# mLSTM weight rows broadcast through a DRAM scratch tile, with retuned schedule costs

A Trainium2 kernel in Tile, reviewed for correctness before it was run.

## The reference

~~~python
import jax, jax.numpy as jnp
from jax import lax
import numpy as np
D_MODEL = 1024
BATCH = 1
SEQ = 256
DEPTH = 2
N_MIXERS = 2
ALPHA = (2 * DEPTH) ** 0.25
BETA = (8 * DEPTH) ** -0.25
LN_EPS = 1e-5
N_A = (DEPTH + 1) // 2
N_B = DEPTH // 2
D_FF = 2816
ML_HEADS = 4
ML_DQK = D_MODEL // (2 * ML_HEADS)
ML_DV = D_MODEL // ML_HEADS
ML_QK = ML_HEADS * ML_DQK
ML_PROJ = 2 * ML_QK + 2 * D_MODEL + 4 * ML_HEADS
CHUNK = 64
HEAD_DIM = 64
N_Q_HEADS = D_MODEL // HEAD_DIM
N_KV_HEADS = 4
GROUP = N_Q_HEADS // N_KV_HEADS
WINDOW = 128
BLOCK = 128
AT_PROJ = (N_Q_HEADS + 2 * N_KV_HEADS) * HEAD_DIM
MASK_VALUE = -1e30
kernel_name = "hybrid_mlstm_swa_macaron_deepnorm"
def layer_norm(x, g, b):
    xf = x.astype(jnp.float32)
    mu = jnp.mean(xf, axis=-1, keepdims=True)
    var = jnp.mean(jnp.square(xf - mu), axis=-1, keepdims=True)
    return ((xf - mu) * lax.rsqrt(var + LN_EPS) * g + b).astype(x.dtype)
def swiglu(x, w_in, w_out):
    gu = x @ w_in
    g, u = gu[..., :D_FF], gu[..., D_FF:]
    return (jax.nn.silu(g) * u) @ w_out
def mlstm_chunkwise(q, k, v, i_pre, f_pre):
    B, H, S, dk = q.shape
    dv = v.shape[-1]
    nc = S // CHUNK
    q = q.astype(jnp.float32).reshape(B, H, nc, CHUNK, dk)
    k = k.astype(jnp.float32).reshape(B, H, nc, CHUNK, dk)
    v = v.astype(jnp.float32).reshape(B, H, nc, CHUNK, dv)
    logf = jax.nn.log_sigmoid(f_pre.astype(jnp.float32)).reshape(B, H, nc, CHUNK)
    ig = i_pre.astype(jnp.float32).reshape(B, H, nc, CHUNK)
    g = jnp.cumsum(logf, axis=-1)
    G = g[..., -1]
    w_end = G[..., None] - g + ig
    a = jnp.max(w_end, axis=-1)
    e_end = jnp.exp(w_end - a[..., None])
    K_c = jnp.einsum('bhcl,bhclv,bhclk->bhcvk', e_end, v, k)
    N_c = jnp.einsum('bhcl,bhclk->bhck', e_end, k)
    def step(carry, inp):
        C, n, m = carry
        Gc, ac, Kc, Nc = inp
        m_new = jnp.maximum(Gc + m, ac)
        sp = jnp.exp(Gc + m - m_new)
        sc = jnp.exp(ac - m_new)
        C_new = sp[..., None, None] * C + sc[..., None, None] * Kc
        n_new = sp[..., None] * n + sc[..., None] * Nc
        return (C_new, n_new, m_new), (C, n, m)
    init = (jnp.zeros((B, H, dv, dk), jnp.float32), jnp.zeros((B, H, dk), jnp.float32),
            jnp.zeros((B, H), jnp.float32))
    xs = (jnp.moveaxis(G, 2, 0), jnp.moveaxis(a, 2, 0), jnp.moveaxis(K_c, 2, 0), jnp.moveaxis(N_c, 2, 0))
    _, (C0, n0, m0) = lax.scan(step, init, xs)
    C0 = jnp.moveaxis(C0, 0, 2)
    n0 = jnp.moveaxis(n0, 0, 2)
    m0 = jnp.moveaxis(m0, 0, 2)
    tril = jnp.tril(jnp.ones((CHUNK, CHUNK), dtype=bool))
    dmat = g[..., :, None] - g[..., None, :] + ig[..., None, :]
    dmat = jnp.where(tril, dmat, MASK_VALUE)
    inter_log = g + m0[..., None]
    m_out = jnp.maximum(inter_log, jnp.max(dmat, axis=-1))
    wts = jnp.exp(dmat - m_out[..., None])
    s_inter = jnp.exp(inter_log - m_out)
    s_qk = jnp.einsum('bhcjd,bhcsd->bhcjs', q, k) * wts
    num = jnp.einsum('bhcjs,bhcsv->bhcjv', s_qk, v) + s_inter[..., None] * jnp.einsum('bhcvd,bhcjd->bhcjv', C0, q)
    den = jnp.sum(s_qk, axis=-1) + s_inter * jnp.einsum('bhcd,bhcjd->bhcj', n0, q)
    den = jnp.maximum(jnp.abs(den), jnp.exp(-m_out))
    h = num / den[..., None]
    return h.reshape(B, H, S, dv)
def mlstm_mixer(x, w_in, gate_b, norm_g, w_out):
    B, S, _ = x.shape
    p = x @ w_in
    q = p[..., :ML_QK].reshape(B, S, ML_HEADS, ML_DQK).transpose(0, 2, 1, 3)
    k = p[..., ML_QK:2 * ML_QK].reshape(B, S, ML_HEADS, ML_DQK).transpose(0, 2, 1, 3) * (ML_DQK ** -0.5)
    v = p[..., 2 * ML_QK:2 * ML_QK + D_MODEL].reshape(B, S, ML_HEADS, ML_DV).transpose(0, 2, 1, 3)
    o = p[..., 2 * ML_QK + D_MODEL:2 * ML_QK + 2 * D_MODEL]
    gates = (p[..., 2 * ML_QK + 2 * D_MODEL:] + gate_b).reshape(B, S, 4, ML_HEADS).transpose(2, 0, 3, 1)
    h_f = mlstm_chunkwise(q, k, v, gates[0], gates[1])
    flip = lambda a: jnp.flip(a, axis=2)
    h_b = flip(mlstm_chunkwise(flip(q), flip(k), flip(v), flip(gates[2]), flip(gates[3])))
    h = h_f + h_b
    mu = jnp.mean(h, axis=-1, keepdims=True)
    var = jnp.mean(jnp.square(h - mu), axis=-1, keepdims=True)
    h = (h - mu) * lax.rsqrt(var + LN_EPS)
    h = h.transpose(0, 2, 1, 3).reshape(B, S, D_MODEL) * norm_g
    out = jax.nn.sigmoid(o.astype(jnp.float32)) * h
    return out.astype(x.dtype) @ w_out
def alibi_slopes():
    return jnp.exp2(-8.0 * jnp.arange(1, N_Q_HEADS + 1, dtype=jnp.float32) / N_Q_HEADS)
def window_attention(x, w_in, sink, w_out):
    B, S, _ = x.shape
    nb = S // BLOCK
    p = x @ w_in
    nq = N_Q_HEADS * HEAD_DIM
    nk = N_KV_HEADS * HEAD_DIM
    q = p[..., :nq].reshape(B, nb, BLOCK, N_KV_HEADS, GROUP, HEAD_DIM)
    k = p[..., nq:nq + nk].reshape(B, S, N_KV_HEADS, HEAD_DIM)
    v = p[..., nq + nk:].reshape(B, S, N_KV_HEADS, HEAD_DIM)
    pad = ((0, 0), (BLOCK, BLOCK), (0, 0), (0, 0))
    kp = jnp.pad(k, pad).reshape(B, nb + 2, BLOCK, N_KV_HEADS, HEAD_DIM)
    vp = jnp.pad(v, pad).reshape(B, nb + 2, BLOCK, N_KV_HEADS, HEAD_DIM)
    kw = jnp.concatenate([kp[:, :-2], kp[:, 1:-1], kp[:, 2:]], axis=2)
    vw = jnp.concatenate([vp[:, :-2], vp[:, 1:-1], vp[:, 2:]], axis=2)
    s = jnp.einsum('bnqkgd,bnskd->bnkgqs', q, kw).astype(jnp.float32) * (HEAD_DIM ** -0.5)
    qi = jnp.arange(BLOCK)[:, None]
    kj = jnp.arange(3 * BLOCK)[None, :]
    rel = qi - kj + BLOCK
    dist = jnp.abs(rel).astype(jnp.float32)
    key_pos = jnp.arange(nb)[:, None] * BLOCK - BLOCK + jnp.arange(3 * BLOCK)[None, :]
    valid = (jnp.abs(rel) <= WINDOW)[None] & ((key_pos >= 0) & (key_pos < S))[:, None, :]
    slopes = alibi_slopes().reshape(N_KV_HEADS, GROUP)
    s = s - slopes[:, :, None, None] * dist
    s = jnp.where(valid[None, :, None, None], s, MASK_VALUE)
    sink_l = sink.astype(jnp.float32).reshape(N_KV_HEADS, GROUP)[None, None, :, :, None, None]
    m = jnp.maximum(jnp.max(s, axis=-1, keepdims=True), sink_l)
    pe = jnp.exp(s - m)
    attn = pe / (jnp.sum(pe, axis=-1, keepdims=True) + jnp.exp(sink_l - m))
    o = jnp.einsum('bnkgqs,bnskd->bnqkgd', attn, vw.astype(jnp.float32)).reshape(B, S, nq)
    return o.astype(x.dtype) @ w_out
def setup_inputs(seed: int = 0) -> dict:
    key = jax.random.key(seed)
    ks = jax.random.split(key, 16)
    nrm = jax.random.normal
    x = nrm(ks[0], (BATCH, SEQ, D_MODEL), jnp.float32)
    ffn_w_in = nrm(ks[1], (DEPTH, 2, D_MODEL, 2 * D_FF), jnp.float32) * D_MODEL ** -0.5
    ffn_w_out = nrm(ks[2], (DEPTH, 2, D_FF, D_MODEL), jnp.float32) * (D_FF ** -0.5 * BETA)
    ln_g = 1.0 + 0.02 * nrm(ks[3], (DEPTH, 3, D_MODEL), jnp.float32)
    ln_b = 0.02 * nrm(ks[4], (DEPTH, 3, D_MODEL), jnp.float32)
    ml_w_in = nrm(ks[5], (N_A, D_MODEL, ML_PROJ), jnp.float32) * D_MODEL ** -0.5
    ml_w_in = ml_w_in.at[..., 2 * ML_QK:2 * ML_QK + D_MODEL].multiply(BETA)
    f_off = jnp.linspace(3.0, 6.0, ML_HEADS, dtype=jnp.float32)
    zero = jnp.zeros((ML_HEADS,), jnp.float32)
    gate_off = jnp.stack([zero, f_off, zero, f_off])
    ml_gate_b = (0.1 * nrm(ks[6], (N_A, 4, ML_HEADS), jnp.float32) + gate_off).reshape(N_A, 4 * ML_HEADS)
    ml_norm_g = 1.0 + 0.02 * nrm(ks[7], (N_A, D_MODEL), jnp.float32)
    ml_w_out = nrm(ks[8], (N_A, D_MODEL, D_MODEL), jnp.float32) * (D_MODEL ** -0.5 * BETA)
    at_w_in = nrm(ks[9], (N_B, D_MODEL, AT_PROJ), jnp.float32) * D_MODEL ** -0.5
    at_w_in = at_w_in.at[..., (N_Q_HEADS + N_KV_HEADS) * HEAD_DIM:].multiply(BETA)
    at_sink = 0.5 * nrm(ks[10], (N_B, N_Q_HEADS), jnp.float32)
    at_w_out = nrm(ks[11], (N_B, D_MODEL, D_MODEL), jnp.float32) * (D_MODEL ** -0.5 * BETA)
    return {"x": x, "ffn_w_in": ffn_w_in, "ffn_w_out": ffn_w_out, "ln_g": ln_g, "ln_b": ln_b,
            "ml_w_in": ml_w_in, "ml_gate_b": ml_gate_b, "ml_norm_g": ml_norm_g, "ml_w_out": ml_w_out,
            "at_w_in": at_w_in, "at_sink": at_sink, "at_w_out": at_w_out}
def reference(x, ffn_w_in, ffn_w_out, ln_g, ln_b, ml_w_in, ml_gate_b, ml_norm_g, ml_w_out,
              at_w_in, at_sink, at_w_out):
    for l in range(DEPTH):
        x = layer_norm(ALPHA * x + 0.5 * swiglu(x, ffn_w_in[l, 0], ffn_w_out[l, 0]), ln_g[l, 0], ln_b[l, 0])
        j = l // N_MIXERS
        if l % N_MIXERS == 0:
            y = mlstm_mixer(x, ml_w_in[j], ml_gate_b[j], ml_norm_g[j], ml_w_out[j])
        else:
            y = window_attention(x, at_w_in[j], at_sink[j], at_w_out[j])
        x = layer_norm(ALPHA * x + y, ln_g[l, 1], ln_b[l, 1])
        x = layer_norm(ALPHA * x + 0.5 * swiglu(x, ffn_w_in[l, 1], ffn_w_out[l, 1]), ln_g[l, 2], ln_b[l, 2])
    return x
_drawn_inputs = setup_inputs
def setup_inputs(seed=0):
    import zlib
    import numpy as np
    out = dict(_drawn_inputs(seed))
    spreads = {}
    factors = {'ml_norm_g': 27.101, 'at_sink': 22.947}
    for name, (base, spread) in spreads.items():
        noise = np.random.default_rng([zlib.crc32(name.encode()), seed]).standard_normal(out[name].shape)
        drawn = base * np.exp(spread * noise) if base else spread * noise
        out[name] = __import__('jax').numpy.asarray(drawn.astype(out[name].dtype))
    for name, factor in factors.items():
        out[name] = (out[name] * factor).astype(out[name].dtype)
    return out
~~~

## The kernel before

This version passed the check below.

Parts that the change does not touch are left out, as marked.

~~~python
from collections import deque
from contextlib import ExitStack
from functools import lru_cache
import numpy as np
import concourse.bass as bass
import concourse.tile as tile
from concourse import mybir
from concourse._compat import with_exitstack
F32 = mybir.dt.float32
FR = mybir.dt.float32r
BF = mybir.dt.bfloat16
AF = mybir.ActivationFunctionType
OP = mybir.AluOpType
AX = mybir.AxisListType
STAGES = 6
D = 1024
S = 256
DEPTH = 2
ALPHA = (2 * DEPTH) ** 0.25
LN_EPS = 1e-5
F = 2816
UNITS = F // 256
SEVENS = {0: 4, 2: 5, 3: 5, 5: 5}
SUMS = {(1, 0): "01", (2, 0): "23", (5, 0): "23"}
A = slice(None)
HOMES = {
# ... lines 27 to 33 left out
    "bank": (2048, 8),
    "const": (1 << 20, 1 << 20),
}
PEND = [6, 4, 6, 6, 6]
XP = [4, 0, 1, 2]
HEADS = ('q*2 qturn q*4 P0 S0 P1 q*1 E0 N0 q*1 S1 q*2 E1 q*4 N1 q*2 T00 P2 P3 S2 q*6 T01 q*2 E2 q*5 '
         'V0 T10 q*1 S3 E3 T11 q*5 N2 q*1 V1 N3 q*1 P4 S4 T20 q*1 T21 E4 q*3 y0*2 T30 V2 q*1 N4 P5 '
         'S5 T31 y0*1 q*1 E5 q*5 T40 V3 y0*1 P6 S6 E6 N6 T41 y0*1 N5 y0*1 V4 T50 P7 T51 S7 E7 y0*2 '
         'N7 V5 y1*1 T60 T61 y0*2 V6 y1*1 T70 y1*1 T71 y1*2 V7 y0*1 y1*1 y0*3')
OWN = [(5, 0), (6, 0), (7, 0)]
MIXES = ('P1*2 u*4 P2*2 p u*2 x1 u*6 x3 g x2 u*4 x4 S1*2 S2*2 S4*2 S3*2 q*8 c q*5 A22*2 q*3 w*1 '
         'q*16 w*1 q*4 H0 q*4 H1 q*8 w*1 M0 q*16 w*1 M1 H2 sig u*3 H3 u*3 M2 u*1 M3 u*9')
FIRST = "T1 P1*2 d P2*2 S1*2 S2*2 S4 d*2 S3*2 S4 A22*2 T0"
FULL = "P1*2 d T1 P2*2 S1*2 S2*2 d S3*2 d S4*2 A22*2 d T0"
SHUT = "T1 P1*2 d P2 d P2 S1*2 S2*2 d S3*2 S4*2 A22*2 T0"
OPEN = "a*1 P1*2 a*3 p P2*2 x1 b*1 x2 S1 b*1 S1 S2 x3 x4 b*1 S2 S4 b*1 S4 t S3*2 d A22*2 T0"
ISSUE = 600.0
LANDING = 2200.0
LOADING = 1400.0
FEW = {"few": 9500.0}
SWITCH = 8000.0
SHARED = ("partition_broadcast", "affine_select", "tensor_scalar", "tensor_tensor")
ADDING = 5500.0
QUEUED = 6000.0
RING = {"SP": (2000.0, 1250.0), "POOL": (2900.0, 1150.0)}
SPARE = {"SP": 300.0, "POOL": 1500.0}
PACKET = {4096: 162.0, 2048: 88.0, 1024: 48.6}
SUMMED = 170.0
HELD = 13
PRESSING = 800.0
EARLY = 60000.0
SEEDING = 3000.0
RAMP = [3550.0, 4250.0, 5750.0, 6500.0, 8000.0, 9050.0, 9750.0, 10400.0, 11750.0]
WARMED, BEGIN = 5400.0, 720.0
@lru_cache(None)
def numbered(shape):
    return np.arange(int(np.prod(shape))).reshape(shape)
def regrouped(a, pattern, sizes):
    left, right = (s.replace("(", " ( ").replace(")", " ) ").split() for s in pattern.split("->"))
    def groups(tokens):
        out, open_ = [], None
        for t in tokens:
            if t == "(":
                open_ = []
            elif t == ")":
                out.append(open_)
                open_ = None
            elif open_ is not None:
                open_.append(t)
            else:
# ... lines 84 to 96 left out
class Room:
    def __init__(self, book, name, shape, dtype, kind):
        self.name, self.shape, self.dtype, self.kind = name, tuple(shape), dtype, kind
        self.n = int(np.prod(shape[1:]))
        assert (2 if dtype is BF else 4) * self.n <= HOMES[kind][0], (name, shape, kind)
        self.writer = np.full((4, self.n), -1)
        self.pe = np.full((4, self.n), -1)
        self.readers = []
        self.steps = []
        self.first = self.last = None
        self.slot = self.real = None
        self.left = 0
        self.until = 0.0
        self.nth = None
        self.onto = False
class View:
    def __init__(self, room, at, ops, dtype):
        self.room, self.at, self.ops, self.dtype = room, at, ops, dtype
    @property
    def shape(self):
        return self.at.shape
    def then(self, at, name, *args, dtype=None, **kw):
        return View(self.room, at, self.ops + ((name, args, kw),), dtype or self.dtype)
    def __getitem__(self, i):
        return self.then(self.at[i], "__getitem__", i)
    def rearrange(self, pattern, **sizes):
        return self.then(regrouped(self.at, pattern, sizes), "rearrange", pattern, **sizes)
    def bitcast(self, dtype):
        return self.then(self.at, "bitcast", dtype, dtype=dtype)
    def to_broadcast(self, shape):
        return self.then(np.broadcast_to(self.at, shape), "to_broadcast", shape)
    def place(self):
        n = self.room.n
        if self.room.kind == "bank":
            return [0], np.array([0])
        parts = self.at[(A,) + (0,) * (self.at.ndim - 1)] // n
        return sorted({int(p) // 32 for p in parts}), np.unique(self.at[0] % n)
    def real(self):
        r = self.room.real
        for name, args, kw in self.ops:
            r = getattr(r, name)(*args, **kw)
        return r
class Rings:
    def __init__(self):
        self.jobs = {"SP": [], "POOL": []}
        self.at = {"SP": 0, "POOL": 0}
        self.got = {"SP": 0, "POOL": 0}
        self.held, self.t, self.turn = deque(), 0.0, "SP"
        self.left = {}
    def run(self, until):
        if until is None:
            c = Rings()
            c.jobs, c.at, c.got = self.jobs, dict(self.at), dict(self.got)
            c.held, c.t, c.turn, c.left = deque(self.held), self.t, self.turn, dict(self.left)
            done = {}
        else:
            c, done = self, None
        while True:
            while len(c.held) < HELD:
                ready = [q for q in ("SP", "POOL") if c.at[q] < len(c.jobs[q]) and c.jobs[q][c.at[q]][0] <= c.t]
                if not ready:
# ... lines 158 to 160 left out
                _, n, each, step = c.jobs[q][c.at[q]]
                c.held.append((each, step, q))
                c.got[q] += 1
                if c.got[q] == n:
                    c.at[q], c.got[q] = c.at[q] + 1, 0
            if not c.held:
                nxt = [c.jobs[q][c.at[q]][0] for q in ("SP", "POOL") if c.at[q] < len(c.jobs[q])]
                if not nxt or until is not None and min(nxt) > until:
                    return done
                c.t = max(c.t, min(nxt))
                continue
            each, step, q = c.held[0]
            if until is not None and c.t + each > until:
                return done
            c.held.popleft()
            c.t += each
            c.left[step] -= 1
            if not c.left[step]:
                del c.left[step]
                if done is not None:
                    done[step] = c.t + RING[q][1]
    def add(self, s, extra=0.0):
# ... lines 183 to 193 left out
class Step:
    def __init__(self, n, engine, name, args, kw, outs, ins):
# ... lines 196 to 198 left out
        self.table = None
        self.start = self.end = None
    def hogs(self):
        wide = [v for v in self.args[1:] if isinstance(v, View) and int(np.prod(v.shape[1:])) > 8]
        return self.engine == "DVE" and len(wide) > 1 and all(v.room.kind != "bank" for v in wide)
    def library(self):
        return {"partition_broadcast": "B", "affine_select": "", "dma_start": ""}.get(self.name, "A")
class Queue:
    def __init__(self, book, engine):
# ... lines 208 to 210 left out
SILU, EXPS, SIGMOID = "silu", "exps", "sigmoid"
TABLE = {AF.Silu: SILU, AF.Exp: EXPS, AF.Ln: EXPS, AF.Sigmoid: SIGMOID}
class Book:
    def __init__(self, nc, pools):
        self.nc, self.pools = nc, pools
        self.steps, self.rooms = [], {kind: [] for kind in HOMES}
        self.tensor, self.vector, self.scalar = Queue(self, "PE"), Queue(self, "DVE"), Queue(self, "ACT")
        self.gpsimd, self.sync = Queue(self, "POOL"), Queue(self, "SP")
        self.loaded, self.table_users, self.narrow = None, [], False
    def tile(self, name, shape, kind, dtype=F32):
        room = Room(self, name, shape, dtype, kind)
        return View(room, numbered(room.shape), (), dtype)
    def note(self, engine, name, args, kw):
        views = [x for x in [*args, *kw.values()] if isinstance(x, View)]
# ... lines 225 to 227 left out
        if name == "tensor_tensor_reduce":
            outs.append(args[-1])
        ins = [v for v in views if not any(v is o for o in outs)]
        s = Step(len(self.steps), engine, name, args, kw, outs, ins)
        self.steps.append(s)
        for v in views:
            if v.room not in s.rooms:
                s.rooms.append(v.room)
        for r in s.rooms:
            if r.kind == "const":
                continue
            if r.first is None:
                r.onto = r.kind == "bank" and engine != "PE"
                r.first, r.nth = s.n, len(self.rooms[r.kind])
# ... lines 242 to 245 left out
        for v in ins:
            r, (q, i) = v.room, v.place()
            for p in q:
                s.deps.update(r.writer[p, i].tolist())
        for v in [v for v in outs if any(v is x for x in args[1:])]:
            q, i = v.place()
            for p in q:
                s.deps.update(v.room.writer[p, i].tolist())
        s.read = set(s.deps)
        for v in outs:
            r, (q, i) = v.room, v.place()
            inside = np.zeros(r.n, bool)
            inside[i] = True
# ... lines 259 to 262 left out
            for other, q_, i_ in r.readers:
                if other is s:
                    continue
                if set(q_) & set(q) and inside[i_].any():
# ... lines 267 to 274 left out
        for v in ins:
            r, (q, i) = v.room, v.place()
            if engine == "PE":
                for p in q:
# ... lines 279 to 290 left out
        self.cost(s)
        s.needs = s.takes
        return s
    def cost(self, s):
        size = lambda v: int(np.prod(v.shape[1:]))
        n = max([size(v) for v in s.outs + s.ins], default=0)
        if s.engine == "PE":
            n = size(s.outs[0])
            s.takes, s.later = (109.0 if s.name == "transpose" else n / 2.4 + (14.3 if n == 512 else 13.3)), 200.0
            narrow = s.name == "matmul" and s.args[1].shape[0] == 64
            if narrow:
                s.takes = 58.5
            if narrow != self.narrow:
                s.takes, self.narrow = s.takes + (255.0 if narrow else 230.0), narrow
        elif s.name == "dma_start":
            s.takes = {"SP": ISSUE, "ACT": 480.0, "POOL": 1250.0}[s.engine]
            s.later = 0.0
        elif s.engine == "DVE":
            psum = any(v.room.kind == "bank" for v in s.ins)
            s.takes, s.later = (n + 71) / 0.96, 120.0
            if s.name == "scalar_tensor_tensor":
                s.takes += 55.0
                if "accum_out" in s.kw:
                    s.takes += 30.0
            if s.name == "tensor_add" and s.outs[0].shape[0] == 64:
                s.takes += 30.0
            if s.name == "tensor_tensor_scan":
                s.takes = 710.0
            if s.name == "tensor_tensor_reduce":
                s.takes = 405.0
            if s.name == "bn_stats":
                s.takes = 728.0 if n == 512 else 335.0
            if s.name == "bn_aggr":
                s.takes = 244.0 if n > 6 else 115.0
        elif s.engine == "ACT":
            psum = any(v.room.kind == "bank" for v in s.ins)
            s.takes, s.later = (n * 0.86 + 44.0 if psum else n * 0.83 + 97.0), 125.0
            if s.name.startswith("preload"):
                s.takes = 1450.0
            if any(isinstance(s.kw.get(k), View) for k in ("bias", "scale")):
                s.takes += 95.0
            if "accum_out" in s.kw:
                s.takes, s.later = s.takes + 93.0, 215.0
        else:
            s.later = 80.0
            s.takes = {"tensor_tensor": 490.0, "partition_broadcast": 500.0, "iota": 600.0,
                       "affine_select": 410.0}.get(s.name, n * 0.93 + 100.0)
            if s.name == "tensor_tensor" and n > 1:
                s.takes = 700.0
            if s.name == "tensor_scalar":
                s.takes = 460.0 if n > 64 else 200.0
    def seen(self, s):
        return s.end + s.later
    def order(self):
        steps = self.steps
# ... lines 346 to 351 left out
    def latest(self):
        steps = self.steps
        extra = [[] for _ in steps]
        for kind, rooms in self.rooms.items():
            held, free = [], HOMES[kind][1]
            for r in rooms:
                if free:
                    free -= 1
                else:
                    held.sort(key=lambda x: x.last)
                    old = held.pop(0)
                    assert old.last < r.first, ("no room", kind, r.name, [x.name for x in held])
                    for s in old.steps:
                        extra[s.n].append(r.first)
                held.append(r)
        t = 0.0
        for s in steps:
            if s.engine == "PE":
                s.due = t
                t += s.takes
        for s in reversed(steps):
            if s.engine == "PE":
                continue
            after = s.later + s.takes
            if s.name == "dma_start":
                after += ADDING + LANDING if s.kw.get("accum_op") is not None else FEW[s.outs[0].room.name] if s.engine == "POOL" else LANDING + LOADING
            s.due = min([steps[d].due for d in [*s.succ, *extra[s.n]]], default=t + 5000.0) - after
    def sequence(self):
# ... lines 380 to 400 left out
        free = {e: BEGIN for e in todo}
        library, held = "A", None
        dma = late = 0.0
        loads = 0
# ... lines 405 to 410 left out
        def homes(s, now):
            need = {}
            for r in s.rooms:
                if r.slot is None:
                    need.setdefault(r.kind, []).append(r)
            t = now
# ... lines 417 to 430 left out
        while len(given) < len(steps):
            best = None
            for e, list_ in todo.items():
# ... lines 434 to 440 left out
                for n in cands:
                    s = steps[n]
                    t = max(free[e], from_(n))
                    if e == "SP":
                        t = max(t, dma - QUEUED)
                    if e == "POOL" and "accum_op" not in s.kw and s.name != "partition_broadcast":
                        t = max(t, s.due - EARLY)
                    if e == "POOL" and s.library() not in ("", library):
# ... lines 449 to 451 left out
                    t = homes(s, t)
                    if t is not None:
                        times.append((t, s.due, n))
                if not times:
                    continue
                now = min(times)[0]
                open_ = [x for x in times if x[0] <= now + 1.0]
                pick = min(open_, key=lambda x: x[1])
                if e in ("DVE", "ACT", "POOL"):
                    pick = self.wait_for(times, open_, pick, now, late)
                if best is None or pick[0] < best[0]:
                    best = (*pick, e)
            assert best is not None, "stuck"
            t, _, n, e = best
            s = steps[n]
            if e == "POOL" and s.name in SHARED and hog[0] <= t < hog[1]:
                s.takes += hog[1] - t
            if e == "PE" and t < WARMED:
                s.takes *= 1.9
            s.start, s.end = t, t + s.takes
            if s.hogs():
                hog = (t, s.end)
                if held is not None and held.start < s.end and t < held.end:
                    more = s.end - max(t, held.start)
                    held.end, held.lands = held.end + more, held.lands + more
                    free["POOL"] += more
                    for d in held.succ:
                        ready[d] = max(ready[d], held.lands)
            s.lands = s.end + s.later
            if s.name == "dma_start":
                if e == "POOL" and s.kw.get("accum_op") is None:
                    s.lands = s.end + FEW[s.outs[0].room.name]
                elif loads < len(RAMP):
                    dma = s.lands = RAMP[loads]
                    rings.t = dma - RING[e][1]
                    loads += 1
                else:
                    for n_, t_ in rings.add(s).items():
                        steps[n_].lands = t_ + SPARE[steps[n_].engine]
                        if steps[n_].engine == "SP":
                            dma = max(dma, t_) if n_ == n else dma
                    loads += 1
            free[e] = s.end
            if e == "POOL":
                library = s.library() or library
                held = s if s.name in SHARED else None
            if e == "PE":
                at += 1
# ... lines 500 to 503 left out
            for r in s.rooms:
                if r.kind == "const":
                    continue
                st = state[r.kind]
                if r.slot is None:
                    full = lambda x: r.kind == "bank" and written[x[1]].all()
                    here = [x for x in st["free"] if full(x)] if r.onto else st["free"]
                    got = min(here, key=lambda x: (max(x[0], t), full(x), x))
                    st["free"].remove(got)
                    r.slot = got[1]
                    st["open"][r.nth] = False
                    st["seq"][:r.nth] += 1
                r.left -= 1
                r.until = max(r.until, s.lands)
                if not r.left:
                    st["free"].append((r.until, r.slot))
                    st["seq"][:r.nth] -= 1
            if e == "PE":
                out = s.outs[0]
                inside = np.unique(out.at[0] % out.room.n)
                if s.name == "transpose" or s.kw["start"]:
                    written[out.room.slot] = False
                else:
                    assert written[out.room.slot][inside].all(), out.room.name
                written[out.room.slot][inside] = True
            for d in s.succ:
                waiting[d] -= 1
                if s.name != "dma_start":
                    same = steps[d].engine == e
                    ready[d] = max(ready[d], s.lands if not same else s.end + 100.0 if n in steps[d].read and e in ("DVE", "ACT") else s.end)
                if not waiting[d] and steps[d].engine != "PE":
                    list_ = todo[steps[d].engine]
# ... lines 536 to 540 left out
    def wait_for(self, times, open_, pick, now, late):
        steps = self.steps
        takes = steps[pick[2]].takes
        for u in sorted(times, key=lambda x: x[1]):
            if u[1] >= pick[1]:
                break
            if now + 1.0 < u[0] < now + takes - 50.0 and now + takes > u[1] + late - PRESSING and (
                    pick[1] + late > u[0] + steps[u[2]].takes + takes):
                fits = [x for x in open_ if now + steps[x[2]].takes <= u[0] + 60.0]
                return min(fits, key=lambda x: x[1]) if fits else u
        return pick
    def emit(self):
        nc = self.nc
        engines = {"PE": nc.tensor, "DVE": nc.vector, "ACT": nc.scalar, "POOL": nc.gpsimd, "SP": nc.sync}
        real = lambda x: x.real() if isinstance(x, View) else x
        for s in self.order():
            for r in s.rooms:
                if r.real is None:
                    pool = self.pools[{"bank": 1, "small": 2, "temp": 2}.get(r.kind, 0)]
                    r.real = pool.tile(list(r.shape), r.dtype, name=r.name, tag=f"{r.kind}{r.slot}", bufs=1)
            getattr(engines[s.engine], s.name)(*[real(x) for x in s.args], **{k: real(x) for k, x in s.kw.items()})
@with_exitstack
def trunk_kernel(ctx: ExitStack, tc: tile.TileContext, x, ffn_w_in, ffn_w_out, ln_g, ln_b, ml_w_in, ml_gate_b,
                 ml_norm_g, ml_w_out, at_w_in, at_sink, at_w_out, out):
    consts = ctx.enter_context(tc.tile_pool(name="consts", bufs=1))
    rooms = ctx.enter_context(tc.tile_pool(name="rooms", bufs=1))
    smalls = ctx.enter_context(tc.tile_pool(name="smalls", bufs=1))
    banks = ctx.enter_context(tc.tile_pool(name="banks", bufs=1, space=bass.MemoryType.PSUM))
    ctx.enter_context(tc.manual_schedule())
    nc = Book(tc.nc, (rooms, banks, smalls))
    stages = [("ffn", 0, 0, 0), ("mlstm", 0, 0, 1), ("ffn", 0, 1, 2),
              ("ffn", 1, 0, 0), ("attn", 1, 0, 1), ("ffn", 1, 1, 2)][:STAGES]
    def const(name, shape, dtype=F32):
        t = consts.tile(list(shape), dtype, name=name)
        v = nc.tile(name, shape, "const", dtype)
        v.room.real = t
        v.room.slot = 0
        return v
    def tok(t):
        return slice(t * 128, (t + 1) * 128)
    def pair(p, *idx):
        return p[0][idx], p[1][idx]
    def bank(shape=(128, 512), name="pw"):
        return nc.tile(name, shape, "bank")
    def temp(name, n=512, dtype=F32):
        return nc.tile(name, (128, n), "temp", dtype)
    def small(name, shape):
        return nc.tile(name, shape, "small")
    def both(name, shape, kind="big"):
        return tuple(nc.tile(name + e, shape, kind, FR) for e in ("_hi", "_lo"))
    def word(src, k, name="raw"):
        t = nc.tile(name, (128, D), "big")
        if isinstance(src, list):
            for j, one in enumerate(src):
                nc.sync.dma_start(t.rearrange("p (k f) -> p k f", k=k)[:, j].rearrange("p (m f) -> p m f", m=one.shape[1]), one)
        else:
            nc.sync.dma_start(t.rearrange("p (k f) -> p k f", k=k), src)
        return t, k
    def split(w, scale=None, halves=False):
        raw, k = w
        hi, lo = nc.tile("w_hi", (128, D), "hi", FR), nc.tile("w_lo", (128, D), "lo", FR)
        for s_ in (slice(0, 512), slice(512, D)) if halves else (A,):
            if scale is None:
                nc.scalar.copy(hi[:, s_], raw[:, s_])
                nc.vector.tensor_sub(lo[:, s_], raw[:, s_], hi[:, s_].bitcast(F32))
# ... lines 606 to 616 left out
    def beside(w, r0, c0, c1):
        return split(word([bass.AP(tensor=w.tensor, offset=w[r0 + 128 * k:r0 + 128 * k + 1, c0:c0 + 1].offset,
                                   ap=[[w.ap[0][0], 128], [c1 - c0, 2], [1, 256]]) for k in range(2)], 2))
    def rows(w, c, scale=None):
# ... lines 621 to 632 left out
    def split_evac(dst, src, scale=None, high=None):
        if scale is None:
            (high or nc.scalar.copy)(dst[0], src)
            nc.vector.tensor_sub(dst[1], src, dst[0].bitcast(F32))
        else:
            nc.scalar.activation(dst[0], src, AF.Copy, scale=scale)
            nc.vector.scalar_tensor_tensor(dst[1], src, scale, dst[0].bitcast(F32), op0=OP.mult, op1=OP.subtract)
    xt = [const(f"x{t}", [128, D]) for t in range(2)]
    xT = tuple(const("xT" + e, [128, 8, S], FR) for e in ("_hi", "_lo"))
    ident = const("ident", [128, 128])
    few = const("few", [128, 192])
    gw = few[:, 0:128].rearrange("p (k g) -> p k g", k=8)
    gcol, sink, neg_sink = few[:, 128:136], few[:, 136:152], few[:, 152:168]
    mhalf, gbias = few[:, 168:170], few[:, 170:171]
    def load_x(t, h):
        s_ = slice(h * 512, h * 512 + 512)
        nc.sync.dma_start(xt[t][:, s_], x[0, t * 128:(t + 1) * 128, s_])
    load_x(0, 0)
    zero = nc.tile("zero", [128, 256], "temp", FR)
    nc.vector.memset(zero.bitcast(F32), 0.0)
    nc.scalar.preload_act_table(AF.Silu)
    ji = nc.tile("ji", [128, 128], "temp", mybir.dt.int32)
# ... lines 655 to 657 left out
    def small_loads():
# ... lines 659 to 661 left out
        for g in range(4):
            r = 32 * (g % 2) + 4 * (g // 2)
            nc.gpsimd.dma_start(gbias[r:r + 4], ml_gate_b[0, 4 * g:4 * g + 4].rearrange("(p o) -> p o", o=1))
        nc.gpsimd.dma_start(sink, bass.AP(tensor=at_sink.tensor, offset=at_sink.offset, ap=[[0, 128], [1, 16]]))
        nc.gpsimd.tensor_scalar(neg_sink, sink, -1.0, None, op0=OP.mult)
    turned = {}
# ... lines 668 to 678 left out
    def load_ln(l, n):
        t = []
        for name, w in (("g", ln_g), ("b", ln_b)):
            a = nc.tile("ln_" + name, [128, D], "big")
            src = w[l, n]
            nc.sync.dma_start(a, bass.AP(tensor=src.tensor, offset=src.offset, ap=[[0, 128], [1, D]]))
            t.append(a)
        return t
    class Norm:
# ... lines 688 to 710 left out
        def finish(self):
# ... lines 712 to 727 left out
            mid = z if self.parted else nc.tile("mid", [128, D], "big")
# ... lines 729 to 776 left out
    def sums_of_x():
        xs, f1 = {}, {}
        def x_sum(name, a, op, b):
            f = temp(name).rearrange("p (k m) -> p k m", k=4)
            nc.vector.tensor_tensor(f, a, b, op=op)
            v = nc.tile(name, (128, 2, 4, 128), "wide" if name in ("S1", "S2") else "big", FR)
# ... lines 783 to 862 left out
    def ffn(l, i, n, pending, last):
# ... lines 864 to 866 left out
        def h_room(width):
            if width == 4:
                return both("h", (128, 4, S), "tall")
            v = nc.tile("hc", (128, 2, 2, S), "big", FR)
# ... lines 871 to 1036 left out
            todo_, last_turn = seven(g)
            todo_["T1"] = [turn]
            run(SHUT if g == sevens - 1 else FULL if g else FIRST, todo_)
            turn = last_turn
        if start:
            small_loads()
        give_gain(norm, load_ln(l, n))
        get = later([lambda c=c: rows(wo, c) for c in range(2 * UNITS)])
        todo = [(c, lambda c=c: get(c)) for c in range(2 * UNITS - 6, 2 * UNITS)]
        return tail(y, lambda c, t: pair(hT[c], A, tok(t)), (todo, todo), norm, last, 4, turn)
    def mlstm(l, n, pending, last):
        va = [both(f"v{t}", (128, 4, 272), "tall") for t in range(2)]
        gwi = nc.tile("gw", (128, 8, 128), "big", FR)
        nc.gpsimd.memset(gwi.bitcast(F32), 0.0)
        for g in range(4):
            c = 32 * (g % 2) + 4 * (g // 2)
            split_evac((gwi[:, :, c:c + 4], gwi[:, :, 64 + c:68 + c]), gw[:, :, 4 * g:4 * g + 4])
        for t in range(2):
            for p, one in zip(va[t], (1.0, 0.0)):
                nc.gpsimd.memset(p[:, :, 256:258].bitcast(F32), one)
        ones = small("ones", (64, 1))
        nc.gpsimd.memset(ones, 1.0)
        def wide_mm(ps, t, get, m, ks=range(8)):
            for k in ks:
                mm3(ps, pair(xT, A, k, tok(t)), pair(get(4 * m + k // 2), A, k % 2), k == 0, k == 7)
        def v_evac(t, m, ps):
            split_evac(pair(va[t], A, slice(2 * m, 2 * m + 2), slice(0, 256)), ps)
        xs, sums = sums_of_x()
        out_ = lambda t, m: (lambda b: v_evac(t, m, b.rearrange("p (h d) -> p h d", h=2)))
        todo_ = strassen(ml_w_in[0], 1024, 1536, SUMS.get((bound[0], 0), ""), xs, out_(0, 0), out_(0, 1), out_(1, 0), out_(1, 1))
        pg = bank((128, S))
        def gates():
            nc.scalar.preload_act_table_set("natural_log_exp_and_others")
            for k in range(8):
                for f in range(2):
                    nc.tensor.matmul(pg, gwi[:, k], xT[f][:, k], start=k == f == 0, stop=k == 7 and f == 1)
            scans()
        wg = later([lambda c0=c0, a=a: wide(ml_w_in[0], a * 256, c0) for c0 in (2048, 2560) for a in range(4)])
        po, sg = {}, {}
        def gate_units(n_):
            for _ in range(n_):
                t, m, k = units.pop(0)
                if k == 0:
# ... lines 1080 to 1083 left out
        def sigm(t, m, ps):
            if t not in sg:
                sg[t] = nc.tile("sg", (128, 2, 512), "big")
# ... lines 1087 to 1091 left out
        scan = nc.tile("scan", (128, 4, S), "big")
        fa, fe, fl, fm = [scan[0:64, n_] for n_ in range(4)]
        gl, ig = temp("gl", S)[0:64], temp("ig", S)[0:64]
        r, f_ = slice(0, 32), slice(32, 64)
        cum, u, pm, ex = fe, ig, fl, fe
        def scans():
            nc.scalar.copy(gl, pg[64:128])
            nc.vector.scalar_tensor_tensor(fa[r], pg[f_], gbias[f_], gl[f_], op0=OP.add, op1=OP.add)
            nc.vector.tensor_scalar(fm[r], fa[r], 0.0, None, op0=OP.min)
            nc.vector.scalar_tensor_tensor(fa[r], fm[r], 2.0, fa[r], op0=OP.mult, op1=OP.subtract)
            nc.scalar.activation(fe[r], fa[r], AF.Exp)
            nc.scalar.activation(fl[r], fe[r], AF.Ln, bias=1.0)
            for d in range(2):
                nc.vector.scalar_tensor_tensor(ig[32 * d:32 * d + 32], pg[r], gbias[r], gl[r], op0=OP.add, op1=OP.add)
            nc.vector.tensor_scalar(fa[r], fe[r], 1.0, None, op0=OP.add)
            nc.vector.scalar_tensor_tensor(fa[r], fa[r], 1.0, fe[r], op0=OP.subtract, op1=OP.subtract)
            nc.vector.tensor_sub(fl[r], fa[r], fl[r])
            nc.vector.tensor_add(fm[r], fm[r], fl[r])
            for d in range(2):
                q = slice(32 * d, 32 * d + 32)
                ord_ = slice(None, None, -1) if d else A
                nc.vector.tensor_tensor_scan(cum[q, ord_], ones[r].to_broadcast([32, S]), fm[r, ord_], 0.0, op0=OP.mult, op1=OP.add)
            nc.vector.tensor_sub(u, ig, cum)
            for d in range(2):
                q = slice(32 * d, 32 * d + 32)
                ord_ = slice(None, None, -1) if d else A
                nc.vector.tensor_tensor_scan(pm[q, ord_], ones[q].to_broadcast([32, S]), u[q, ord_], 0.0, op0=OP.mult, op1=OP.max)
            nc.vector.scalar_tensor_tensor(ex, cum, -1.0, pm, op0=OP.mult, op1=OP.subtract)
        ucol = temp("ucol", 128).rearrange("p (t c) -> p t c", t=2)
        ecol = temp("ecol", 128).rearrange("p (t c) -> p t c", t=2)
        def columns():
            pt = bank((128, 2, 2, 64))
            for m, src in enumerate((u, ex)):
                for t in range(2):
                    nc.tensor.transpose(pt[:, m, t], src[:, tok(t)], ident[:64, :64])
            nc.vector.tensor_copy(ucol, pt[:, 0])
            nc.scalar.activation(ecol, pt[:, 1], AF.Exp)
        qT = both("q", (128, 4, S))
        kT = both("k", (128, 4, S))
        wt = []
        def weights(h):
            w = nc.tile("wt", (128, 2, 3, 128), "big")
            for d in range(2):
                nc.sync.dma_start(w[:, d, 0:2].rearrange("p b m -> p (b m)"), pm[36 * d + h:36 * d + h + 1, None].to_broadcast([1, 128, S]))
            for d, blk in ((0, 1), (1, 0)):
                c = 36 * d + h
                nc.scalar.activation(w[:, d, 2], w[:, d, blk], AF.Exp, bias=ucol[:, 1 - blk, c:c + 1], scale=-1.0)
                for sb in range(2):
                    nc.scalar.activation(w[:, d, sb], w[:, d, sb], AF.Exp, bias=ucol[:, sb, c:c + 1], scale=-1.0)
            for d in range(2):
                nc.gpsimd.affine_select(w[:, d, 0:2], w[:, d, 0:2], pattern=[[0, 2], [1 - 2 * d, 128]],
                                        compare_op=OP.is_ge, fill=0.0, base=0, channel_multiplier=2 * d - 1)
            wt.append(w)
        wqk = later([lambda g=g, m=m, a=a: narrow(ml_w_in[0], a * 512, 512 * m + 256 * g)
                     for g in range(2) for m in range(2) for a in range(2)])
        pq = {}
        def qk(g, m, f, k):
            if f == k == 0:
                pq[g, m] = bank((128, 2, S))
            p = pq[g, m]
            mm3(p[:, f], pair(wqk(4 * g + 2 * m + k // 4), A, k % 4, tok(f)), pair(xT, A, k), k == 0, k == 7)
            if f == 1 and k == 7:
                hs = slice(2 * g, 2 * g + 2)
                if m == 0:
                    split_evac(pair(qT, A, hs), p)
# ... lines 1157 to 1162 left out
        def scores(h):
# ... lines 1164 to 1166 left out
            w = wt[h]
            diag = p[:, None, 0:4:3, :].to_broadcast([128, 2, 2, 128])
            nc.vector.tensor_mul(w[:, :, 0:2], diag, w[:, :, 0:2])
            nc.vector.tensor_mul(w[:, :, 2], p[:, 1:3], w[:, :, 2])
# ... lines 1171 to 1174 left out
        hx = [nc.tile(f"h{t}", (128, 4, 256), "wide") for t in range(2)]
# ... lines 1176 to 1244 left out
    def attn(l, n, pending, last):
# ... lines 1246 to 1249 left out
        dist = nc.tile("dist", (128, 2, S), "big")
        far = temp("far").rearrange("p (t s) -> p t s", t=2)
        nc.gpsimd.iota(far, pattern=[[128, 2], [-1, S]], base=0, channel_multiplier=1, allow_small_or_imprecise_dtypes=True)
        nc.scalar.activation(dist, far, AF.Abs)
        nc.vector.tensor_scalar(far, dist, 128.0, 1e33, op0=OP.is_gt, op1=OP.mult)
        nc.vector.tensor_add(dist, dist, far)
        va = [nc.tile(f"v{t}", (128, 4, 2, 64), "wide", FR) for t in range(2)]
        kT = both("kT", (128, 4, S))
# ... lines 1258 to 1309 left out
        def scores(j):
# ... lines 1311 to 1313 left out
            for t in range(2):
                sc[j, t] = nc.tile("sc", (128, 2, 272), "temp")
# ... lines 1316 to 1338 left out
        def turn(j, sb):
# ... lines 1340 to 1343 left out
            d = nc.tile(f"pr{sb}", (128, 2, 2, S), "big", FR)
# ... lines 1345 to 1411 left out
_INS = ['x', 'ffn_w_in', 'ffn_w_out', 'ln_g', 'ln_b', 'ml_w_in', 'ml_gate_b', 'ml_norm_g', 'ml_w_out',
        'at_w_in', 'at_sink', 'at_w_out']
_OUTS = [((1, 256, 1024), 'float32')]
def kernel(**inputs):
# ... lines 1416 to 1422 left out
    for name in _INS:
        a = _np.ascontiguousarray(inputs[name])
        arrays[f"in_{name}_dram"] = a
        args.append(nc.dram_tensor(f"in_{name}_dram", a.shape, _mybir.dt.from_np(a.dtype), kind="ExternalInput").ap())
    for i, (shape, dtype) in enumerate(_OUTS):
        dt = _mybir.dt.from_np(_np.dtype(dtype))
        args.append(nc.dram_tensor(f"out_{i}_dram", shape, dt, kind="ExternalOutput").ap())
# ... lines 1430 to 1434 left out
~~~

## The change

The mLSTM weight tiles need each head's running-maximum row, forward and backward, copied to all 128 partitions. Instead of broadcasting every row from one SBUF partition with two DMAs per head, the kernel stores the eight `pm` rows once into a DRAM scratch tile `far`. Each head then loads both directions with a single broadcast DMA. The scheduler's cost model is also refined: a longer 64-partition add, and a charge when a two-input Vector op overlaps a GpSimd `partition_broadcast` or `affine_select`.

~~~diff
--- before.py
+++ after.py
@@ -52,8 +52,9 @@
 LOADING = 1400.0
 FEW = {"few": 9500.0}
 SWITCH = 8000.0
 SHARED = ("partition_broadcast", "affine_select", "tensor_scalar", "tensor_tensor")
+STRIDING, SHARING = ("partition_broadcast", "affine_select"), 210.0
 ADDING = 5500.0
 QUEUED = 6000.0
 RING = {"SP": (2000.0, 1250.0), "POOL": (2900.0, 1150.0)}
 SPARE = {"SP": 300.0, "POOL": 1500.0}
@@ -312,9 +313,9 @@
                 s.takes += 55.0
                 if "accum_out" in s.kw:
                     s.takes += 30.0
             if s.name == "tensor_add" and s.outs[0].shape[0] == 64:
-                s.takes += 30.0
+                s.takes += 107.0
             if s.name == "tensor_tensor_scan":
                 s.takes = 710.0
             if s.name == "tensor_tensor_reduce":
                 s.takes = 405.0
@@ -469,8 +470,11 @@
             if e == "PE" and t < WARMED:
                 s.takes *= 1.9
             s.start, s.end = t, t + s.takes
             if s.hogs():
+                if held is not None and held.name in STRIDING and t < held.end:
+                    s.takes += SHARING
+                    s.end += SHARING
                 hog = (t, s.end)
                 if held is not None and held.start < s.end and t < held.end:
                     more = s.end - max(t, held.start)
                     held.end, held.lands = held.end + more, held.lands + more
@@ -563,8 +567,9 @@
 def trunk_kernel(ctx: ExitStack, tc: tile.TileContext, x, ffn_w_in, ffn_w_out, ln_g, ln_b, ml_w_in, ml_gate_b,
                  ml_norm_g, ml_w_out, at_w_in, at_sink, at_w_out, out):
     consts = ctx.enter_context(tc.tile_pool(name="consts", bufs=1))
     rooms = ctx.enter_context(tc.tile_pool(name="rooms", bufs=1))
+    outer = ctx.enter_context(tc.tile_pool(name="outer", bufs=1, space=bass.MemoryType.DRAM))
     smalls = ctx.enter_context(tc.tile_pool(name="smalls", bufs=1))
     banks = ctx.enter_context(tc.tile_pool(name="banks", bufs=1, space=bass.MemoryType.PSUM))
     ctx.enter_context(tc.manual_schedule())
     nc = Book(tc.nc, (rooms, banks, smalls))
@@ -1054,8 +1059,10 @@
         for t in range(2):
             for p, one in zip(va[t], (1.0, 0.0)):
                 nc.gpsimd.memset(p[:, :, 256:258].bitcast(F32), one)
         ones = small("ones", (64, 1))
+        far = nc.tile("far", (1, 2, 4, S), "const")
+        far.room.real, far.room.slot = outer.tile([1, 2, 4, S], F32, name="far"), 0
         nc.gpsimd.memset(ones, 1.0)
         def wide_mm(ps, t, get, m, ks=range(8)):
             for k in ks:
                 mm3(ps, pair(xT, A, k, tok(t)), pair(get(4 * m + k // 2), A, k % 2), k == 0, k == 7)
@@ -1115,8 +1122,10 @@
             for d in range(2):
                 q = slice(32 * d, 32 * d + 32)
                 ord_ = slice(None, None, -1) if d else A
                 nc.vector.tensor_tensor_scan(pm[q, ord_], ones[q].to_broadcast([32, S]), u[q, ord_], 0.0, op0=OP.mult, op1=OP.max)
+            for d in range(2):
+                nc.sync.dma_start(far[0, d], pm[36 * d:36 * d + 4])
             nc.vector.scalar_tensor_tensor(ex, cum, -1.0, pm, op0=OP.mult, op1=OP.subtract)
         ucol = temp("ucol", 128).rearrange("p (t c) -> p t c", t=2)
         ecol = temp("ecol", 128).rearrange("p (t c) -> p t c", t=2)
         def columns():
@@ -1130,10 +1139,9 @@
         kT = both("k", (128, 4, S))
         wt = []
         def weights(h):
             w = nc.tile("wt", (128, 2, 3, 128), "big")
-            for d in range(2):
-                nc.sync.dma_start(w[:, d, 0:2].rearrange("p b m -> p (b m)"), pm[36 * d + h:36 * d + h + 1, None].to_broadcast([1, 128, S]))
+            nc.sync.dma_start(w[:, :, 0:2].rearrange("p d b m -> p d (b m)"), far[:, :, h].to_broadcast([128, 2, S]))
             for d, blk in ((0, 1), (1, 0)):
                 c = 36 * d + h
                 nc.scalar.activation(w[:, d, 2], w[:, d, blk], AF.Exp, bias=ucol[:, 1 - blk, c:c + 1], scale=-1.0)
                 for sb in range(2):
~~~

## The check

The check is the build for the chip, then a run in the instruction-level simulator with its race detector on. The run must end, and the outputs must be finite and agree with the reference within bounds. The ways it can end:

A. it passes
B. a data race: two accesses to the same memory (SBUF, PSUM or DRAM) that nothing orders, a PSUM bank conflict among them
C. a semaphore race: a wait that different increments can meet, or an increment or clear that is not ordered with a wait and can change what the wait sees
D. deadlock or hang: instructions wait on each other for ever, whether the build finds the cycle, the simulator stops, or the run times out
E. NaN or inf turns up in an output or on the way
F. wrong values: finite, but they differ from the reference by more than the check allows
G. a read of memory that was never written or still holds another tile's data, or an access out of bounds
H. the build refuses the kernel: no space, an operand or instruction that the hardware rules do not allow, or a check of the builder such as low-precision accumulation
I. the chip stops the program with an error

## The review, before the run

**Row and shape checks.** `pm` is `scan[0:64, 2]`. Forward heads sit in rows 0..3 and backward heads in rows 36..39, matching `c = 36 * d + h`. The store `far[0, d] <- pm[36 * d:36 * d + 4]` is [4, 256] on both sides. The load is [128, 2, 256] on both sides, because `b m` of `w[:, :, 0:2]` merges to 256 contiguous words. Safe.

**Const bookkeeping.** `far` needs 8192 bytes against a `const` limit of 1 << 20. Its slot is set to 0 and `real` is set before emission, so neither `homes` nor `emit` tries to allocate it. Safe.

**Cost edits.** `SHARING`, `STRIDING` and 107.0 change only predicted times. `held` is tested for None before `.name` is read. They can move the order but cannot drop a dependency.

**Order of store and load.** This is the doubtful place. `Book` reorders steps from its own dependency sets, and Tile sees the instructions only in the order that `emit` produces. `Book` must therefore know that every load of `far` follows the stores. It learns this through `View.place()`, which assumes dim 0 is the partition: `np.unique(self.at[0] % n)`.

- Store: `far[0, d]` removes the leading dim, so `at` has shape (4, 256) and dim 0 is now the head. `at[0]` is head 0 only. The recorded words are 0..255 for d=0 and 1024..1279 for d=1. Words 256..1023 and 1280..2047 keep `writer == -1`.
- Load: `far[:, :, h].to_broadcast([128, 2, S])` keeps the leading dim. Its recorded words are 256h..256h+255 and 1024+256h..1024+256h+255.
- h=0 finds both stores. For h=1, 2 and 3 every lookup gives -1, so those loads have no predecessor in `Book`.

The old load read `pm[36 * d + h:...]`, an ordinary partition view, and so depended on the scan.

**Does the missing edge bite?** The three loads now look like weight prefetches: they are ready at time zero and wait only for a `big` slot and their turn by `due` on SP. By these costs the PE needs about 2.6 to 2.9 us per word. A 512 KiB word takes roughly 1.3 us to load, so SP runs ahead as far as rooms allow.

With around ten words buffered in raw and hi/lo rooms, loads go out some 25 us before they are due. M1 comes 56 `q` units after `c`, about 20 us at 0.36 us each, plus `A22*2`. The h=1 load is due about 8 us before M1. It can therefore go out about 10 us before `c`.

The store must wait for the whole scan chain, including four 710 ns scans. That chain also has to finish before `columns()`, so the store probably lands within a few microseconds of `c`. The load very plausibly comes first. The `HOMES` counts are not visible, so this is an estimate.

**Consequence.** If the h=1 load is emitted first, Tile sees a read of `far` with no earlier write and can only make the store wait for the load. The load then takes unwritten DRAM: either it is refused as such, or NaN reaches `AF.Exp` in `weights(1)`. If emission happens to put the stores first, Tile sees the true DRAM overlap and adds the completion wait. The Trainium skill's DMA page says that wait is needed, since sharing a queue does not order two DMAs. The kernel would then be correct.

**Other items.**
- Race: Tile orders whatever it sees, in either direction. Low risk.
- Deadlock: emission follows one simulated sequence, and `homes` guards the slots. Low risk.
- Build: `Rings.add` is not visible for a 4-row store. Small risk.
- Numerics: the same fp32 bytes are copied, so there is no change.

**Least trust:** `far[0, d]` as a store destination, as seen by `place()`.

Chances: A 0.33, B 0.02, C 0.01, D 0.02, E 0.22, F 0.04, G 0.29, H 0.06, I 0.01.

Forecast: G

## The result

The version produced NaN or inf.

~~~text
NonfiniteError: far_77 has 65536 nan elements, 100%
~~~

## The repair

A later version passed the same check. Against the failing version:

~~~diff
--- before.py
+++ after.py
@@ -1118,19 +1118,19 @@
                 q = slice(32 * d, 32 * d + 32)
                 ord_ = slice(None, None, -1) if d else A
                 nc.vector.tensor_tensor_scan(cum[q, ord_], ones[r].to_broadcast([32, S]), fm[r, ord_], 0.0, op0=OP.mult, op1=OP.add)
             nc.vector.tensor_sub(u, ig, cum)
             for d in range(2):
                 q = slice(32 * d, 32 * d + 32)
                 ord_ = slice(None, None, -1) if d else A
                 nc.vector.tensor_tensor_scan(pm[q, ord_], ones[q].to_broadcast([32, S]), u[q, ord_], 0.0, op0=OP.mult, op1=OP.max)
             for d in range(2):
-                nc.sync.dma_start(far[0, d], pm[36 * d:36 * d + 4])
+                nc.sync.dma_start(far[0:1, d], pm[36 * d:36 * d + 4])
             nc.vector.scalar_tensor_tensor(ex, cum, -1.0, pm, op0=OP.mult, op1=OP.subtract)
         ucol = temp("ucol", 128).rearrange("p (t c) -> p t c", t=2)
         ecol = temp("ecol", 128).rearrange("p (t c) -> p t c", t=2)
         def columns():
             pt = bank((128, 2, 2, 64))
             for m, src in enumerate((u, ex)):
                 for t in range(2):
                     nc.tensor.transpose(pt[:, m, t], src[:, tok(t)], ident[:64, :64])
             nc.vector.tensor_copy(ucol, pt[:, 0])
~~~

## Why

**The fault.** The store drops the leading dim of a view whose bookkeeping treats dim 0 as the partition:

`nc.sync.dma_start(far[0, d], pm[36 * d:36 * d + 4])`

`View.place()` records the words of a view as `np.unique(self.at[0] % n)`, which is one partition's share. `far` has shape (1, 2, 4, 256), so n = 2048 and everything lies in its single row. After `far[0, d]`, `at` has shape (4, 256), and `at[0]` is head 0 alone.

- The recorded writes are words 0..255 for d=0 and 1024..1279 for d=1: 512 words out of the 2048 that the two DMAs really write.
- The load `far[:, :, h].to_broadcast([128, 2, S])` keeps its leading dim. It records 256h..256h+255 and 1024+256h..1024+256h+255.
- For h=0 these meet both stores. For h=1, 2 and 3 every entry of `r.writer[p, i]` is still -1, the initial value, so `s.deps.update(...)` gives the load no producer.

`Book` picks the emission order from its own dependency sets. A load of head 1, 2 or 3 therefore needs only a room for `w` and a turn on SP. It need not wait for the scans that make `pm`, while the stores must.

Tile sees instructions in emitted order. For a load emitted before the stores there is no earlier write of `far` to wait for. The later store can only be ordered after that load.

**The message.** The load reads 128 x 2 x 256 = 65536 elements through the broadcast, although the tile holds 2048. "100%" NaN means that neither direction's rows were there, which fits a load ahead of both stores.

The name and count alone are not proof. The attention stage has `far = temp("far")`, which is also 128 x 512 = 65536 elements. That tile is untouched by the change, is written by `iota` before it is read, and existed in the version that passed. The repair settles the matter.

**The repair.** It changes one line, to `far[0:1, d]`. The leading dim stays, `at` becomes (1, 4, 256), and `at[0]` covers all 1024 words of that direction. The two stores now fill `writer` for 0..1023 and 1024..2047.

Each load h then depends on both stores and is emitted after them, so Tile sees write before read. The bytes moved are the same in both versions. What changes is the dependency, so this is a cure and not a silenced check.

The cost edits (`STRIDING, SHARING`, the 107.0) and the DRAM pool `outer` remain unchanged in the repaired version. They are not the fault, though the costs may shift which load is picked when.

**Not settled.** The emission order is not printed, nor which of heads 1 to 3 was read first. How the suffix 77 is assigned is not shown.

## On a chip

Very likely yes: the early load would broadcast whatever bytes the DRAM scratch held, so the weights of that head would be wrong unless those bytes happened to be right, and nothing in the printed code would raise an error. This rests on the emission order that the NaN points to and on the Trainium skill's DMA page, which says a DMA that reads what another writes needs a wait on its completion; no chip run is shown.

## The review in hindsight

The review found the cause. The deciding step was working `place()` through for both sides: "Words 256..1023 and 1280..2047 keep `writer == -1`", so the loads for h=1, 2 and 3 "have no predecessor in `Book`". It then argued by timing that such a load goes out before the store, and the run agrees.

It chose the neighbouring letter. It left open "either it is refused as such, or NaN reaches `AF.Exp` in `weights(1)`" and put 0.29 on G against 0.22 on E. The run reported NaN on `far` itself, so the DRAM source is what was flagged, ahead of any activation.

The real flaw is in the closing numbers. A was given 0.33, the largest single chance, while the forecast line says G. By the review's own dependency count, three of the four loads had no producer and were ready from the start. E and G together had 0.51; that missing producer deserved a larger share still against a pass resting on a lucky order.

## What to carry to other kernels

When a kernel keeps its own dependency records, check every new kind of buffer against the convention those records assume, here that dim 0 of a view is the partition. An integer index that drops that dim can shrink the recorded region while the real transfer stays whole. For each store and load of a scratch buffer, write out the recorded element ranges and confirm that the recorded stores cover all that each load reads, for every trip and not only the first.
